# A change to a kernel

A Trainium2 kernel in raw Bass. Each change is traced through the code before it is run; then its result is given, and at the end why.

## The inputs

From the reference program:

~~~python
D_MODEL = 2048
BATCH = 1
SEQ = 256
DEPTH = 2
D_FOURIER = D_MODEL // 2
FOURIER_GROUPS = 8
FOURIER_GROUP_DIM = D_FOURIER // FOURIER_GROUPS
V_HEAD_DIM = 128
D_ATTN = D_MODEL // 2
N_HEADS = D_ATTN // V_HEAD_DIM
QK_NOPE_DIM = 128
QK_ROPE_DIM = 64
QK_HEAD_DIM = QK_NOPE_DIM + QK_ROPE_DIM
Q_LORA_RANK = D_MODEL // 4
KV_LORA_RANK = D_MODEL // 8
D_MIX = D_FOURIER + D_ATTN
IN_SPLITS = (D_FOURIER, D_FOURIER, Q_LORA_RANK, KV_LORA_RANK, QK_ROPE_DIM, D_ATTN)
D_IN = sum(IN_SPLITS)
ROPE_THETA = 10000.0
Q_BLOCK = 128
NORM_EPS = 1e-6
DEEPNORM_ALPHA = (2 * DEPTH) ** 0.25
DEEPNORM_BETA = (8 * DEPTH) ** -0.25
EPS = 1e-6
POOL_WINDOWS = (2, 4, 8, 16)
POOL_GROUPS = len(POOL_WINDOWS)
POOL_WIDTH = D_MODEL // 2
POOL_GC = POOL_WIDTH // POOL_GROUPS
DSA_HEADS = 16
DSA_HEAD_DIM = 64
DSA_WIDTH = DSA_HEADS * DSA_HEAD_DIM
IDX_HEADS = 16
IDX_DIM = 64
DSA_MAX_TOPK = 256
SWA_Q_HEADS = 32
SWA_KV_HEADS = 4
SWA_HEAD_DIM = 64
SWA_WIDTH = SWA_Q_HEADS * SWA_HEAD_DIM
def setup_inputs(seed=0):
    out = dict(first_inputs(seed))
    for name, value in second_inputs(seed + 1).items():
        if name != "x":
            out[name + "_2"] = value
    return out
def setup_inputs(seed=0):
    import zlib
    import numpy as np
    out = dict(_drawn_inputs(seed))
    spreads = {}
    factors = {'b_ada': 4.751,
     'q_norm': 8.0,
     'w_q_b': 3.031,
     'kv_norm': 8.0,
     'even_norm_2': 3.85,
     'even_pool_scale_2': 8.0,
     'even_q_gain_2': 8.0,
     'even_k_gain_2': 8.0,
     'odd_norm_2': 8.0,
     'odd_q_gain_2': 8.0,
     'odd_k_gain_2': 8.0,
     'odd_sinks_2': 34.63}
    for name, (base, spread) in spreads.items():
        noise = np.random.default_rng([zlib.crc32(name.encode()), seed]).standard_normal(out[name].shape)
        drawn = base * np.exp(spread * noise) if base else spread * noise
        out[name] = jnp.asarray(drawn.astype(out[name].dtype))
    for name, factor in factors.items():
        out[name] = (out[name] * factor).astype(out[name].dtype)
    return out
~~~

## The kernel

This version passes the check below. Parts that the changes do not touch are left out, as marked.

~~~python
import math
from collections import Counter
from contextlib import ExitStack
import numpy as np
import concourse.bass as bass
from concourse import mybir
F32 = mybir.dt.float32
F32R = mybir.dt.float32r
I32 = mybir.dt.int32
ALU = mybir.AluOpType
ACT = mybir.ActivationFunctionType
AX = mybir.AxisListType
D = 2048
S = 256
KT = D // 128
# ... lines 16 to 21 left out
NSTG = 9
EXTRA = 9
NSPLIT = 4
# ... lines 25 to 30 stand in the diff
    0, 4096, 6144, 8192, 8448, 8704, 8832, 10368, 11136, 11904, 12288, 12672, 13056)
K3, V3, KS3 = 8192, 9216, 11904
YE = [(UU, UU + 1024), (UU, UU + 1024), (MP, IQ + 768), (4096, 5120)]
PT2X = dict(even=(IQ, IQ + 384), odd=(V3 + 512, KS3 + 512))
PLACE = dict(qn=16, kvn=24, ps=28, en=36, on=52, even_q_gain_2=68, even_k_gain_2=69, odd_q_gain_2=70, odd_k_gain_2=71)
NV = 72
class Free:
    def __init__(self, bufs):
        self.free = [(b, ()) for b in bufs]
    def get(self):
# ... lines 41 to 46 stand in the diff
        self.count = Counter()
        self.active, self.queued = [], []
        self.jobs = []
        self.banks = Free([0, 1])
        self.pairs = Free([0, 1, 2])
        self.tmps = Free([0, 1])
        self.his = Free(range(NSPLIT))
        self.stgs = Free(range(NSTG + EXTRA))
# ... lines 55 to 71 left out
        self.gate = [None] * 4
        self.gate_free = [None] * 4
        self.h_free = self.z_free = self.zw = self.mod_free = None
        self.ar = ()
        self.mm_last = self.ln_in = self.later = self.pool_mm = self.toep = None
        self.ss = None
    def tick(self, name, by=1):
        self.count[name] += by
        return (name, self.count[name])
    def step(self, kind, **s):
        self.order.append((kind, s))
        return s
# ... lines 84 to 88 left out
    def start(self, gen):
        self.queued.append(gen)
# ... lines 91 to 98 left out
    def drain(self, done=None):
# ... lines 100 to 113 left out
    def pair_put(self, n, *signals):
        if n == 2:
            self.banks.put(2, *signals)
            self.banks.put(3, *signals)
        else:
            self.pairs.put(n, *signals)
    def prep(self, job):
        slot, free = self.stgs.get()
        while not self.starting and slot >= NSTG:
            self.retired.extend(free)
            slot, free = self.stgs.get()
# ... lines 125 to 131 stand in the diff
            a, b = self.tick("hi"), self.tick("lo")
            self.step("split", slot=slot, n=job["n"], hi=hi, ld=ld, hfree=hfree, hi_done=a)
            job["split"] = b
        elif job["mode"] == "ada":
            job["dve"](job)
    def run(self):
        n = len(self.jobs)
        held, weights = [], 0
        for i in range(n + AHEAD):
            job = self.jobs[i] if i < n else dict(mode=None)
# ... lines 142 to 166 left out
    def group(self, cols, units, post, pre=None, late=None, early=None):
        g = {}
        n = sum(c[2] for c in cols)
        for q in range(8):
            src, at = [], 0
# ... lines 172 to 174 left out
            def body(job, q=q):
                if q == 0:
                    g["pair"], g["free"] = self.pairs.get()
                tok = self.tick("mm")
                here = early is not None and q < 2
                self.step("mm", q=q, early=early if here else None, pair=g["pair"], free=g["free"] if q == 0 else (), split=job["split"],
                          hi=job["hi"], slot=job["slot"], units=units, h=[self.y_early[q]] * 2 if here else [self.h[2 * q], self.h[2 * q + 1]],
                          h_hi=[self.h_hi[2 * q], self.h_hi[2 * q + 1]] if job.get("fresh") else None)
                self.his.put(job["hi"], tok)
                self.stgs.put(job["slot"], tok)
                g["mm"] = tok
                self.mm_last = tok
            def done():
                free = post(g["pair"], g["mm"])
                if callable(free):
                    self.later = lambda: self.pair_put(g["pair"], *free())
                else:
# ... lines 192 to 197 stand in the diff
        for q in range(nq):
            def body(job, q=q):
                free = ()
                if q == 0:
                    g["pair"], free = self.pairs.get()
                tok = self.tick("mm")
                self.step("direct", q=q, nk=nk, pair=g["pair"], free=free, ld=job["ld"], split=job.get("split"), lat=Tk["lat"],
                          hi=job.get("hi"), slot=job["slot"], units=units, base=base)
                if split:
                    self.his.put(job["hi"], tok)
                self.stgs.put(job["slot"], tok)
                g["mm"] = tok
            def done():
                free = post(g["pair"], g["mm"])
                self.pair_put(g["pair"], *free)
            self.jobs.append(dict(mode="split" if split else "raw", src=src(q), n=sum(x[1] for x in src(q)), mm=body, pre=pre if q == 0 else None,
                                  post=done if q == nq - 1 else None))
    def ada(self, l, c0, n):
        st, out = {}, []
        per = 1024 // n
        for q in range(KT // per):
            def body(job, q=q):
                free = ()
                if q == 0:
                    st["a"], free = self.accs.get()
                    st["t"] = [None, None]
                prev = list(st["t"])
                for i in range(per):
                    st["t"][i] = self.tick("ada")
                self.step("ada", slot=job["slot"], per=per, n=n, q=q, a=st["a"], free=free, prev=prev, ld=job["ld"])
                self.stgs.put(job["slot"], st["t"][per - 1])
# ... lines 229 to 258 left out
                def body(job, q=q, half=half):
                    if half == 0:
                        st["shift"] = job
                        if q == 0:
                            st["bank"], st["free"] = self.now(self.banks)
                        return
                    other = st["shift"]
                    mm = self.tick("adap_mm")
                    self.step("adap", q=q, bank=st["bank"], free=st["free"] if q == 0 else (),
                              slots=[other["slot"], job["slot"]], ld=[other["ld"], job["ld"]])
                    self.stgs.put(other["slot"], mm)
                    self.stgs.put(job["slot"], mm)
                    st["mm"] = mm
                    if q == KT // 2 - 1:
                        st["a"], afree = self.accs.get()
                        st["ev"] = self.tick("adap_out")
                        self.step("adap_out", bank=st["bank"], mm=mm, a=st["a"], free=afree)
                        self.banks.put(st["bank"], st["ev"])
# ... lines 277 to 300 left out
    def ln(self, x, post=None):
# ... lines 302 to 315 left out
    def post_norm(self, l):
# ... lines 317 to 326 left out
        self.ar = (tk[3],)
        self.h_free = self.mm_last
        return self.step("post_norm", **s)
# ... lines 330 to 356 stand in the diff
            hh, c = self.tick("h_hi"), self.tick("h_lo")
            self.step("y_split", q=q, y=[self.y[2 * q], self.y[2 * q + 1]], last=last if early is not None else (last,), hh=hh,
                      early=early)
# ... lines 360 to 370 stand in the diff
    def out_post(self, l, g):
        def post(pair, mm):
            free = []
            for t in range(2):
                a = self.tick("out_in")
                free.append(a)
                s = dict(l=l, g=g, t=t, pair=pair, mm=mm)
                if l < 2:
                    i, ifree = self.now(self.tmps)
                    x, st = self.tick("out_x"), self.tick("out_stat")
                    self.step("out", tmp=i, tfree=ifree, gate=self.gate[g], prod=a, sum=x, **s)
                    self.gate_free[g] = a
                    self.tmps.put(i, x)
                    self.x[t, g] = st
                elif l == 2:
                    i, ifree = self.now(self.tmps)
                    sq = self.tick("sumsq")
                    self.step("out", tmp=i, tfree=ifree, done=a, **s)
                    self.tmps.put(i, sq)
                    self.x[t, g] = sq
                else:
                    self.step("out", done=a, **s)
                    self.x[t, g] = a
            return free
        return post
    def w_out(self, l, w):
# ... lines 397 to 403 stand in the diff
                    if l == 2:
                        self.toep = self.tick("toep_landed", 96)
                        self.step("toep_windowed", logits=("sm_logit", self.count["sm_logit"]), pool=self.pool_mm)
            self.group([(w, g * 512, 512)], B2, self.out_post(l, g), late=late, early=l)
    def mla(self, l):
        w = f"w_in{l}"
        Tk, arf = {}, []
# ... lines 411 to 414 left out
        def raw_post(first, n):
            def post(pair, mm):
                free = []
                if l == 0 and first == 0:
                    arf.extend(self.retired)
                    arf.extend(t for slot, toks in self.stgs.free for t in toks if slot >= NSTG)
                for b in range(n):
                    c, a = self.tick("raw"), self.tick("raw_sq")
                    self.step("raw_out", pair=pair, b=b, o=(first + b) * S, mm=mm, free=tuple(arf), raw=c)
                    Tk["sq", first + b], Tk["raw", first + b] = a, c
                    free += [c]
                if first == 4:
                    a = self.tick("kr_out")
                    self.step("kr_out", pair=pair, mm=mm, free=tuple(arf))
                    free.append(a)
                    self.start(rope(KR, a, "kr"))
                    self.start(latents())
                return free
# ... lines 433 to 475 left out
            def post(pair, mm):
                a = self.tick("u_out")
                self.step("u_out", pair=pair, mm=mm, j=j, free=tuple(arf))
                Tk["u", j] = a
                for g in range(4 * j, 4 * j + 4):
                    self.start(fourier(g))
                return [a]
# ... lines 483 to 518 left out
        def q_post(g):
            def post(pair, mm):
                a, c = self.tick("q_out"), self.tick("qr_out")
                self.step("q_out", pair=pair, mm=mm, g=g, free=tuple(arf))
                Tk["q", 2 * g] = Tk["q", 2 * g + 1] = a
                self.start(rope(QR + g * S, c, ("qr", g)))
                return [a, c]
            return post
# ... lines 527 to 535 left out
            def post(pair, mm):
                a, c = self.tick("k_out"), self.tick("v_out")
                self.step("kv_out", pair=pair, mm=mm, g=g, free=tuple(arf), lat=Tk["lat"])
                Tk["k", 2 * g] = Tk["k", 2 * g + 1] = a
                Tk["v", g] = c
                self.start(heads(2 * g))
                if g == 3:
                    self.pbuf.put(3, mm)
                return [a, c]
# ... lines 545 to 547 left out
        def heads(h):
# ... lines 549 to 572 left out
            for n in range(2):
# ... lines 574 to 578 left out
                i, ifree = yield from self.take(self.ptbuf)
# ... lines 580 to 589 left out
                a = self.tick("av")
# ... lines 591 to 600 stand in the diff
            yield
        ((b0, f0), (b1, f1)), bufs = yield from self.take_two(self.banks, self.rbuf)
        mm = self.tick("sm_mm")
        self.step("sm_mm", layer=kind, h=h, banks=[b0, b1], free=[f0, f1], q=qtok, k=ktok)
        yield
        L, nm, nmx, ss, es, ex, d = ([None, None] for _ in range(7))
# ... lines 607 to 638 left out
        mm = self.tick("sv_mm")
# ... lines 640 to 647 left out
    def head_rinv(self, nb, qbase, qtoks, v, out):
        b, fr = yield from self.take(self.banks)
        mm = None
        for k in range(nb):
            while not self.sqbuf.free or ("q", k) not in qtoks:
                yield
            i, ifree = self.sqbuf.get()
            a = self.tick("qsq")
            self.step("qsq", buf=i, bfree=ifree, src=qbase + k * S, q=qtoks["q", k])
            yield
            yield
            mm = self.tick("qsum")
            self.step("qsum", bank=b, free=fr, k=k, nb=nb, buf=i, a=a)
            self.sqbuf.put(i, mm)
            yield
        n = 4 * nb
        a = self.tick("rinv_in")
        self.step("rinv_in", bank=b, n=n, v=v, mm=mm)
        self.banks.put(b, a)
        yield
        y, t = self.small(n), self.small(n)
        self.step("rinv_y", n=n, v=v, y=y, t=t, a=a)
        ry = self.tick("rinv_y")
        yield
        self.step("rinv", n=n, v=v, y=y, ry=ry)
        out["t"] = self.tick("rinv")
    def k_norm(self, parts, sq, raw, gq, gk, Tk, second=False):
# ... lines 675 to 703 left out
    def even(self):
        w, l = "even_w_in", 2
        Tk, arf = {}, []
        def begin():
            arf.extend(self.ar)
            Tk["mp"], Tk["pw"] = self.tick("mp_landed", 16), self.tick("pw_landed", 16)
# ... lines 710 to 724 stand in the diff
            self.start(value_iw(vi))
            self.start(self.k_norm([(256, K2, IK2)], [k1], [k2], "even_q_gain_2", "even_k_gain_2", Tk, True))
            self.start(scores())
            return [k2, vi]
        def value_iw(vi):
            b, fr = yield from self.take(self.banks)
            mm = self.tick("vi_mm")
            self.step("vi_mm", bank=b, free=fr, vi=vi)
            yield
# ... lines 734 to 741 stand in the diff
                yield
            for h in range(0, 16, 2):
                ((b0, f0), (b1, f1)), bufs = yield from self.take_two(self.banks, self.rbuf)
# ... lines 745 to 747 left out
                L, a = [None, None], [None, None]
# ... lines 749 to 766 left out
            for h in range(0, 16, 2):
# ... lines 768 to 781 stand in the diff
                a = self.tick("p_out")
                self.step("p_out", pair=pair, mm=mm, j=j, free=free)
                Tk["p", j] = a
                for g in (2 * j, 2 * j + 1):
                    self.start(pooling(g))
                return [a]
# ... lines 788 to 806 left out
        def q_rinv():
# ... lines 808 to 817 stand in the diff
        Tk, arf, tm = {}, [], {}
        qr = [{} for _ in range(4)]
        def begin():
            arf.extend(self.ar)
# ... lines 822 to 824 left out
        def kv_post(pair, mm):
            r = [self.tick("k3_out") for _ in range(2)]
            s = [self.tick("k3_sq") for _ in range(2)]
            self.step("k3_out", pair=pair, mm=mm, free=tuple(arf), r=r)
            self.start(self.k_norm(parts, s, r, "odd_q_gain_2", "odd_k_gain_2", Tk))
            Tk["v"] = self.tick("v3_out")
# ... lines 831 to 844 stand in the diff
            while ("k", 1) not in Tk:
                yield
# ... lines 847 to 856 stand in the diff
        del self.jobs[n0:]
        out, e = [], 0
        for i, j in enumerate(body):
            due = some * (i + 1) / n1 if i < n1 else some + (len(extra) - some) * (i + 1 - n1) / (len(body) - n1)
# ... lines 861 to 886 left out
    def whole(self):
# ... lines 888 to 890 left out
        first, rest = self.jobs[0:24], self.jobs[24:]
# ... lines 892 to 933 left out
        for c0 in (2 * D, 2 * D + 1024):
            ex += self.ada(0, c0, 1024)
        for c0 in (0, 1024, D, D + 1024):
# ... lines 937 to 944 left out
        for c0 in (2 * D, 2 * D + 1024):
# ... lines 946 to 952 left out
        def norm3():
            self.ar = (self.mm_last,)
            self.h_free = self.mm_last
            self.rms(self.x[1, 3], None, 8)
        self.lead(norm3, lambda qs: self.transposed("on", None, qs), self.odd)
        self.w_out(3, "odd_w_out")
# ... lines 959 to 966 stand in the diff
UKV3 = [unit("A", 0, n * S, n * 128) for n in range(2)] + [unit("B", 1, t * S, 256, 256, t) for t in range(2)]
UKV = [unit("A", 0, 0, 0), unit("A", 0, S, 256), unit("B", 1, 0, 128, 256, 0), unit("B", 1, S, 128, 256, 1)]
# ... lines 969 to 971 left out
    def wait_ge(self, signal):
        if signal is None:
            return
        name, v = signal
        if self.passed.get(name, 0) < v:
            self.passed[name] = v
            self.eng.wait_ge(SEM[name], v)
    def wait_all(self, signals):
        for s in signals:
            self.wait_ge(s)
SEM = {}
def build(nc, A):
    with ExitStack() as ctx:
        def sb(name, shape, dt=F32):
            return ctx.enter_context(nc.sbuf_tensor(name, shape, dt))
# ... lines 987 to 994 left out
        with ExitStack() as same:
            stg = [same.enter_context(nc.sbuf_tensor(f"stg{i}", [128, 2, 512], F32)) for i in range(NSTG)]
            AR = same.enter_context(nc.sbuf_tensor("AR", [128, 14080], F32))
        wlo = [sb(f"wlo{i}", [128, 2, 512], F32R) for i in range(NSTG)]
# ... lines 999 to 1006 stand in the diff
        GT = sb("GT", [128, D])
        AC = sb("AC", [128, D])
        TMP = [sb(f"TMP{i}", [128, 512]) for i in range(2)]
        for whole, tiles in ((AR, stg), (ARL, wlo)):
# ... lines 1011 to 1028 left out
        MOD = sb("MOD", [128, 32])
# ... lines 1030 to 1036 left out
        PM = [ctx.enter_context(nc.psum_tensor(f"PM{i}", [128, 512], F32)) for i in range(4)]
        PB = [ctx.enter_context(nc.psum_tensor(f"PB{i}", [128, 512], F32)) for i in range(4)]
        PM += PB[2:4]
        scr = nc.dram_tensor("r_scratch", [64, 384], F32, kind="Internal").ap()
        cst = A["consts"]
        XN = Z[:, :, :].rearrange("p k s -> p (k s)").rearrange("p (t n) -> p t n", t=2)
        weights = {f"w_ada{l}": A["w_ada"][l] for l in range(2)}
# ... lines 1044 to 1048 left out
        def ar(o, n):
            return AR[:, o:o + n]
# ... lines 1051 to 1056 left out
            return ARL[:, at:at + 512].rearrange("p (k s) -> p k s", k=2)
        def bcast(ap, n):
# ... lines 1059 to 1064 stand in the diff
            t = stg[s["slot"]]
            return t[:, i, :] if s["per"] == 2 else t[:, :, :].rearrange("p k n -> p (k n)")
# ... lines 1067 to 1087 left out
        def sync(e):
            q = Queue(e)
            e.dma_start(ROWS[0:16, :], A["c"].rearrange("a (k p) -> (a k) p", p=128)).then_inc(SEM["c_landed"], 16)
            e.dma_start(IDN[:, :], cst[:, 0:128]).then_inc(SEM["c_landed"], 16)
            for t in range(2):
                e.dma_start(X[:, t, :], A["x"][0, t * 128:(t + 1) * 128, :]).then_inc(SEM["x_landed"], 16)
            for kind, s in plan.order:
                if kind == "load":
# ... lines 1096 to 1102 stand in the diff
                            dst = stg[slot][:, :, :].rearrange("p k n -> p (k n)")
                            src = weights[w][k * 128:(k + 1) * 128, c0:c0 + n]
                        e.dma_start(dst, src).then_inc(SEM[f"landed{slot}"], 16)
            q.wait_ge(("out_landed", 128))
            q.wait_ge(("scr_landed", 32))
        def gpsimd(e):
            q = Queue(e)
            e.dma_start(BRW[:, :], A["b_ada"].rearrange("l (b p) -> (l b) p", p=128)).then_inc(SEM["brw_landed"], 16)
            for dst, src in (
# ... lines 1112 to 1115 left out
                e.dma_start(dst, src).then_inc(SEM["const_landed"], 16)
            for place, n, src in (("qn", 8, A["q_norm"]), ("kvn", 4, A["kv_norm"]), ("ps", 8, A["even_pool_scale_2"]),
                                  ("en", 16, A["even_norm_2"]), ("on", 16, A["odd_norm_2"])):
                at = PLACE[place]
                e.dma_start(ROWS[at:at + n, :], src.rearrange("l (b p) -> (l b) p", p=128)).then_inc(SEM["rows_landed"], 16)
            for name in ("even_q_gain_2", "even_k_gain_2", "odd_q_gain_2", "odd_k_gain_2"):
                at = PLACE[name]
                for h in range(2):
                    src = cst[0:1, 4608:4672] if name.startswith("even") and h == 0 else A[name]
                    e.dma_start(ROWS[at:at + 1, 64 * h:64 * h + 64], src).then_inc(SEM["rows_landed"], 16)
            e.dma_start(AR[0:1, 512:768].bitcast(I32), A["positions"]).then_inc(SEM["pos_landed"], 16)
            e.dma_start(AR[0:32, 384:416], A["rel_bias_2"]).then_inc(SEM["rel_landed"], 16)
            e.dma_start(SNK[:, :], bass.AP(A["odd_sinks_2"].tensor, 0, [[0, 128], [1, 32]])).then_inc(SEM["rel_landed"], 16)
            def toeplitz(dst, h0, n):
                src = bass.AP(scr.tensor, h0 * 384, [[1, 128], [384, n], [1, 256]])
                e.dma_start(dst.rearrange("p (h j) -> p h j", h=n), src).then_inc(SEM["toep_landed"], 16)
            for kind, s in plan.order:
                if kind == "setup":
                    q.wait_ge(("buckets", 1))
                    e.dma_start(scr[0:32, :], AR[0:32, 896:1280]).then_inc(SEM["scr_landed"], 16)
                    q.wait_ge(("buckets", 2))
                    e.dma_start(scr[32:64, :], AR[0:32, 2560:2944]).then_inc(SEM["scr_landed"], 16)
                elif kind == "mla_begin":
                    q.wait_all(s["free"])
                    e.dma_start(ar(FM, 1024).rearrange("p (g d) -> p g d", g=8),
                                A["w_fmix"][s["l"]].rearrange("g c d -> c g d")).then_inc(SEM["fm_landed"], 16)
                elif kind == "ln_load":
                    q.wait_ge(s["scores"])
                    for o, v in ((0, A["ln_g"]), (D, A["ln_b"])):
                        src = bass.AP(v.tensor, s["l"] * D, [[0, 128], [1, D]])
                        e.dma_start(ar(o, D), src).then_inc(SEM["ln_landed"], 16)
# ... lines 1147 to 1165 left out
        def tensor(e):
# ... lines 1167 to 1169 left out
            def mm(out, l, r, start, stop):
                return e.matmul(out, l, r, start=start, stop=stop, skip_group_check=True)
            for kind, s in plan.order:
                if "bank" in s and kind != "setup":
                    B = PB[s["bank"]]
                if kind == "mm":
                    q.wait_all(s["free"])
                    q.wait_ge(s["split"])
                    H, L = whi[s["hi"]], wlo[s["slot"]]
                    ins = None
                    for kk in range(2) if s["h_hi"] else ():
                        k = 2 * s["q"] + kk
                        q.wait_ge(s["h_hi"][kk])
# ... lines 1183 to 1194 left out
                    for kk in range(2) if s["h_hi"] else ():
                        k = 2 * s["q"] + kk
                        q.wait_ge(s["h"][kk])
# ... lines 1198 to 1206 left out
                    for kk in () if s["h_hi"] else range(2):
                        k = 2 * s["q"] + kk
                        q.wait_ge(s["h"][kk])
                        opened = set()
                        for u in s["units"]:
# ... lines 1212 to 1220 left out
                            else:
                                out = b[:, u["off"]:u["off"] + u["n"]]
                                tk = slice(u["t"] * 128, u["t"] * 128 + 128)
# ... lines 1224 to 1229 stand in the diff
                    q.wait_ge(s["ld"])
                    q.wait_ge(s["lat"])
                    W = stg[s["slot"]]
# ... lines 1233 to 1249 left out
                elif kind == "direct":
                    q.wait_all(s["free"])
                    q.wait_ge(s["split"])
# ... lines 1253 to 1510 left out
        def scalar(e):
# ... lines 1512 to 1514 left out
            def act(out, x, f=ACT.Copy, **k):
                return e.activation(out, x, f, **k)
            for kind, s in plan.order:
# ... lines 1518 to 1539 left out
                elif kind == "trans":
# ... lines 1541 to 1567 left out
                    else:
                        q.wait_ge(s["aff"])
                        q.wait_ge(s["h_free"])
                        act(Hh[:, 2 * s["q"]:2 * s["q"] + 2, :], two(TMP[s["tmp"]][:, :])).then_inc(SEM["h_hi"], 1)
                elif kind == "xn":
                    cols = slice(512 * s["c"], 512 * s["c"] + 512)
# ... lines 1574 to 1588 left out
                elif kind == "post_norm":
                    q.wait_ge(s["z_free"])
                    for n in range(4):
                        t, cols = n // 2, slice(1024 * (n % 2), 1024 * (n % 2) + 1024)
# ... lines 1593 to 1599 stand in the diff
                    sl = slice(2 * s["q"], 2 * s["q"] + 2)
                    q.wait_all(s["y"])
                    q.wait_all(s["last"])
                    act(y_place(s, 0), Z[:, sl, :]).then_inc(SEM["h_hi"], 1)
                elif kind == "out" and s["l"] == 2:
                    t, g = s["t"], s["g"]
                    q.wait_ge(s["done"])
                    q.wait_all(s["tfree"])
# ... lines 1608 to 1616 left out
                elif kind == "kr_out":
                    q.wait_ge(s["mm"])
                    q.wait_all(s["free"])
                    act(ar(KR, S), P1[:, 0:S]).then_inc(SEM["kr_out"], 1)
# ... lines 1621 to 1683 left out
                elif kind == "qsq":
                    q.wait_ge(s["q"])
                    q.wait_all(s["bfree"])
                    act(ar(SQ2 + s["buf"] * 512, S), ar(s["src"], S), ACT.Square).then_inc(SEM["qsq"], 1)
                elif kind == "iq_out":
                    q.wait_ge(s["mm"])
                    q.wait_all(s["free"])
                    for m in range(2):
                        act(ar(s["dst"] + 2 * m * S, 512), (P0, P1)[m][:, :]).then_inc(SEM[s["sig"]], 1)
# ... lines 1693 to 1701 stand in the diff
                    act(rbuf(s["buf"]), B[:, 0:384], ACT.Relu, scale=0.125).then_inc(SEM["idx_relu"], 1)
                elif kind == "p_out":
                    q.wait_ge(s["mm"])
                    q.wait_all(s["free"])
                    dst = AC[:, s["j"] * 1024:(s["j"] + 1) * 1024].rearrange("p (g t n) -> p g t n", g=2, t=2)
# ... lines 1707 to 1725 left out
        def vector(e):
            q = Queue(e)
            own = [0]
            def seen(ins):
                own[0] += 1
                ins.then_inc(SEM["ve"], 1)
                return ("ve", own[0])
# ... lines 1733 to 1794 left out
            for kind, s in plan.order:
# ... lines 1796 to 1803 left out
                    e.tensor_tensor(wlo[s["slot"]][:, :, 0:n], stg[s["slot"]][:, :, 0:n], whi[s["hi"]][:, :, 0:n].bitcast(F32),
                                    ALU.subtract).then_inc(SEM["lo"], 1)
# ... lines 1806 to 1892 left out
                elif kind == "xn":
                    cols = slice(512 * s["c"], 512 * s["c"] + 512)
# ... lines 1895 to 1904 left out
                elif kind == "post_norm":
# ... lines 1906 to 1908 left out
                    for t in range(2):
# ... lines 1910 to 1912 left out
                        for o in (0, 1024):
                            x = X[:, t, o:o + 1024]
# ... lines 1915 to 1920 stand in the diff
                    q.wait_ge(s["pr"])
                    q.wait_all(s["z"])
                    stt(zz, T[:, :], 0.5, zz, ALU.mult, ALU.mult).then_inc(SEM["gate_y"], 1)
# ... lines 1924 to 1929 left out
                elif kind == "out":
# ... lines 1931 to 1933 left out
                    if s["l"] < 2:
                        T = TMP[s["tmp"]]
                        q.wait_ge(s["gate"])
                        q.wait_all(s["tfree"])
# ... lines 1938 to 1940 left out
                        stt(x, x, ALPHA, T[:, :], ALU.mult, ALU.add).then_inc(SEM["out_x"], 1)
# ... lines 1942 to 1945 left out
                elif kind == "raw_out":
# ... lines 1947 to 1949 left out
                    e.tensor_copy(ar(RAW + s["o"], S), (P0, P1)[b // 2][:, (b % 2) * S:(b % 2 + 1) * S]).then_inc(SEM["raw"], 1)
                elif kind == "rope":
# ... lines 1952 to 1954 left out
                    q.wait_all(s["tfree"])
                    e.tensor_tensor(T[:, 0:S], B[:, 0:S], SIN[:, :], ALU.mult).then_inc(SEM["rope_sin"], 1)
# ... lines 1957 to 1959 left out
                    e.tensor_tensor(dst, dst, T[:, 0:S], ALU.add).then_inc(SEM["rope"], 1)
# ... lines 1961 to 1972 left out
                        ins = e.tensor_scalar(TMP[s["tmp"]][:, c * 128:(c + 1) * 128], IDN[:, :], y[:, c:c + 1], None, ALU.mult)
# ... lines 1974 to 2071 left out
                elif kind == "kn_diag":
# ... lines 2073 to 2081 left out
                    q.wait_all(s["tfree"])
                    for c in range(4):
                        ins = e.tensor_scalar(TMP[s["tmp"]][:, c * 128:(c + 1) * 128], IDN[:, :], y[:, c:c + 1], None, ALU.mult)
# ... lines 2085 to 2091 left out
                    q.wait_ge(a)
                    e.tensor_scalar(k, k, VEC[:, g2:g2 + 1], None, ALU.mult).then_inc(SEM["kn"], 1)
# ... lines 2094 to 2100 stand in the diff
                    q.wait_all(s["free"])
                    e.tensor_copy(two(ar(V2, 128)), pv[:, :, 0:64]).then_inc(SEM["v2"], 1)
                    e.tensor_scalar(two(RIW[:, 0:32]), pv[:, :, 64:80], 0.25, None, ALU.mult).then_inc(SEM["iw"], 1)
                elif kind == "idx_acc":
                    h, L, acc = s["h"], rbuf(s["buf"]), ar(SCO, 384)
# ... lines 2106 to 2143 left out
                elif kind == "k3_out":
                    q.wait_ge(s["mm"])
                    q.wait_all(s["free"])
                    for n in range(2):
                        e.tensor_copy(ar(K3 + n * S, S), P0[:, n * S:(n + 1) * S]).then_inc(SEM["k3_out"], 1)
# ... lines 2149 to 2224 left out
~~~

## The check

Each version is built for the chip and then run in the instruction-level simulator with its race detector on. The run must end, and the outputs must be finite and agree with the reference within bounds. A version can fail by a data race, a semaphore race, a deadlock, NaN or inf, wrong values, a read of memory that it has not written, or a refusal by the build. The simulator fills memory that was never written with NaN and refuses most reads of bytes that still belong to an earlier tile. The race detector takes semaphore waits and drains, with what follows from them, as order. Queue order serves between TensorE's matmuls and transposes, except in the row-tile case below; on another engine it does not order a compute instruction's write after an earlier compute instruction's read, whatever the distance. It also counts as data races, when nothing orders them, two engines on one PSUM bank and 32-partition quadrant, reads included; two matmuls from different row tiles of one tiling mode into one bank and quadrant; and two Pool instructions in which different Q7 cores both read or both write the same 16 partitions, the cores being counted from each operand's start partition. A wait on an engine's compute instruction covers its earlier compute instructions. Most reads of SBUF or PSUM bytes last written under another tensor's name are refused, padding included.

## Change 1, to the kernel above

~~~diff
--- before.py
+++ after.py
@@ -25,6 +25,7 @@
 AHEAD = 3
 WINDOW = 6
 SLACK = 4
+NARROW = (0,)
 QT, QR, KN, VV, KR, UU, PP, PT, LAT, FM = 0, 2048, 3072, 5120, 7168, 7424, 9472, 10496, 11520, 13056
 RAW, SQ = 3072, 4608
 T0, IQ, Q2, K2, IK2, V2, MP, RR, PT2, SCO, VI, MSK, SQ2 = (
@@ -41,6 +42,9 @@
         return self.free.pop(0)
     def put(self, b, *signals):
         self.free.append((b, signals))
+def unit(kind, bk, off, c0, n=128, t=0):
+    return dict(kind=kind, bk=bk, off=off, c0=c0, n=n, t=t)
+WIDE2 = [unit("A", j, 0, j * 128) for j in range(2)]
 class Plan:
     def __init__(self):
         self.order = []
@@ -125,7 +129,7 @@
         job["slot"] = slot
         ld = self.tick(f"landed{slot}", 16 * len(job["src"]))
         job["ld"] = ld
-        self.step("load", slot=slot, src=job["src"], free=free)
+        self.step("load", slot=slot, src=job["src"], nk=job.get("nk", 2), free=free)
         if job["mode"] == "split":
             hi, hfree = self.his.get()
             job["hi"] = hi
@@ -192,6 +196,34 @@
                     self.pair_put(g["pair"], *free)
             self.jobs.append(dict(mode="split", src=src, n=n, mm=body, pre=pre if q == 0 else late if q == 3 else None,
                                   post=done if q == 7 else None))
+    def wide(self, w, c0, post, cols=None, units=WIDE2):
+        g = {}
+        nk = 4 if cols is None else 2
+        for q in range(KT // nk):
+            if cols is None:
+                src, n = [(0, 256, w, nk * q, c0)], 512
+            else:
+                src, n = [], 0
+                for (w, c, m) in cols:
+                    src.append((n, m, w, nk * q, c))
+                    n += m
+            def body(job, q=q):
+                if q == 0:
+                    g["pair"], g["free"] = self.pairs.get()
+                tok = self.tick("mm")
+                self.step("wide", q=q, nk=nk, pair=g["pair"], free=g["free"] if q == 0 else (), split=job["split"], hi=job["hi"],
+                          slot=job["slot"], units=units, h=[self.h[nk * q + i] for i in range(nk)])
+                self.his.put(job["hi"], tok)
+                self.stgs.put(job["slot"], tok)
+                g["mm"] = tok
+                self.mm_last = tok
+            def done():
+                free = post(g["pair"], g["mm"])
+                if callable(free):
+                    self.later = lambda: self.pair_put(g["pair"], *free())
+                else:
+                    self.pair_put(g["pair"], *free)
+            self.jobs.append(dict(mode="split", nk=nk, src=src, n=n, mm=body, post=done if q == KT // nk - 1 else None))
     def direct(self, split, nk, src, units, base, post, Tk, pre=None):
         g = {}
         nq = nk // 2
@@ -330,27 +362,38 @@
     def gate_post(self, l, blocks):
         def post(pair, mm):
             if blocks[-1] == KT - 1:
-                self.y_split(range(2, 6), mm)
+                self.y_split(range(2, blocks[0] // 2), mm)
                 return lambda: gate(pair, mm)
             free = gate(pair, mm)
-            if blocks[0] == 8:
+            if blocks[-1] == 11:
                 self.y_early = [self.y_split((q,), (("sm_mm", self.count["sm_mm"]), ("pw_mm", self.count["pw_mm"]),
                                                     ("idx_mm", self.count["idx_mm"]), ("fw_mm", self.count["fw_mm"]),
                                                     ("fs_mm", self.count["fs_mm"])), l) for q in range(2)]
             return free
         def gate(pair, mm):
             free = []
-            for j in range(2):
+            for j in range(len(blocks) // 2):
                 b0 = blocks[2 * j]
                 self.drain(lambda: self.z[b0] is not None and self.z[b0 + 1] is not None)
                 i, ifree = self.now(self.tmps)
                 th, pr, y = self.tick("gate_tanh"), self.tick("gate_in"), self.tick("gate_y")
-                self.step("gate", b0=b0, tmp=i, tfree=ifree, pair=pair, j=j, mm=mm, th=th, pr=pr, z=[self.z[b0], self.z[b0 + 1]])
+                fold = self.tick("fold") if len(blocks) == 2 else None
+                self.step("gate", b0=b0, fold=fold, tmp=i, tfree=ifree, pair=pair, j=j, mm=mm, th=th, pr=pr, z=[self.z[b0], self.z[b0 + 1]])
                 free.append(pr)
                 self.tmps.put(i, y)
                 self.y[b0] = self.y[b0 + 1] = y
+            if fold:
+                free.append(fold)
             return free
         return post
+    def gates(self, l, w, c0, c1):
+        for b in range(0, KT, 4):
+            c = c0 + 128 * b if b < 8 else c1 + 128 * (b - 8)
+            if l in NARROW:
+                self.group([(w, c, 512)], A4, self.gate_post(l, list(range(b, b + 4))))
+            else:
+                for i in (0, 2):
+                    self.wide(w, c + 128 * i, self.gate_post(l, [b + i, b + i + 1]))
     def y_split(self, qs, last, early=None):
         c = None
         for q in qs:
@@ -360,11 +403,11 @@
             if early is None:
                 self.h[2 * q] = self.h[2 * q + 1] = c
         return c
-    def y_rest(self):
+    def y_rest(self, qs):
         self.drain()
         self.pbuf.free = [f for f in self.pbuf.free if f[0] != 3]
         self.later()
-        c = self.y_split((6, 7), None)
+        c = self.y_split(qs, None)
         self.z_free = c
         for k in range(KT):
             self.z[k] = None
@@ -397,7 +440,7 @@
         for g in range(4):
             def late(g=g):
                 if g == 0:
-                    self.y_rest()
+                    self.y_rest((6, 7) if l in NARROW else (7,))
                     if l < 2:
                         self.ln_in = self.tick("ln_landed", 32)
                         self.step("ln_load", l=l, scores=("score_mm", self.count["score_mm"]))
@@ -591,10 +634,7 @@
                 self.step("av", h=h + n, bank=b, mm=mm, zw=self.zw)
                 self.banks.put(b, a)
                 self.z[8 + h + n] = a
-        for g in range(2):
-            self.group([(w, 1024 + g * 512, 512)], A4, self.gate_post(l, list(range(4 * g, 4 * g + 4))))
-        for g in range(2):
-            self.group([(w, 2880 + g * 512, 512)], A4, self.gate_post(l, list(range(8 + 4 * g, 12 + 4 * g))))
+        self.gates(l, w, 1024, 2880)
         return begin
     def softmax_heads(self, kind, h, Tk, qtok, ktok, ttok, rq, mask, zb):
         while "t" not in rq:
@@ -710,15 +750,20 @@
             Tk["T"] = self.toep = self.tick("toep_landed", 16)
             self.step("even_begin", free=tuple(arf), x=self.x[1, 3])
         qr = {}
-        def iq_post(j):
+        def iq_post(pair, mm):
+            for m in range(2):
+                Tk["iq", m] = self.tick("iq_out")
+            self.step("iq_out", pair=pair, mm=mm, dst=IQ, free=tuple(arf), sig="iq_out")
+            return [Tk["iq", 1]]
+        def iq_wide(j):
             def post(pair, mm):
-                for m in range(2):
-                    Tk["iq", 2 * j + m] = self.tick("iq_out")
-                self.step("iq_out", pair=pair, mm=mm, dst=IQ + 4 * j * S, free=tuple(arf), sig="iq_out")
-                return [Tk["iq", 2 * j + 1]]
+                Tk["iq", j] = self.tick("iq_wide")
+                self.step("q_wide", pair=pair, mm=mm, dst=IQ + 2 * j * S, free=tuple(arf), sig="iq_wide")
+                return [Tk["iq", j]]
             return post
-        for j in range(2):
-            self.group([(w, 4224 + j * 512, 512)], A4, iq_post(j))
+        self.group([(w, 4224, 512)], A4, iq_post)
+        for j in (2, 3):
+            self.wide(w, 4224 + j * 256, iq_wide(j))
         def ik_post(pair, mm):
             k2, k1, vi = self.tick("ik_out"), self.tick("ik_sq"), self.tick("vi_out")
             self.step("ik_out", pair=pair, mm=mm, free=tuple(arf), k2=k2)
@@ -734,8 +779,8 @@
             Tk["v"], Tk["iw"] = self.tick("v2"), self.tick("iw")
             self.step("vi", bank=b, mm=mm, free=tuple(arf))
             self.banks.put(b, Tk["iw"])
-        self.group([(w, 5248, 64), (w, 3072, 128), (w, 5312, 16)],
-                   [unit("A", 0, 0, 0), unit("A", 1, 0, 128, 80)], ik_post)
+        self.wide(w, None, ik_post, [(w, 5248, 64), (w, 3072, 128), (w, 5312, 16)],
+                  [unit("A", 0, 0, 0), unit("A", 1, 0, 128, 80)])
         def scores():
             last = None
             while ("k", 0) not in Tk or "iw" not in Tk:
@@ -768,14 +813,13 @@
                 self.start(self.softmax_heads("even", h, Tk, Tk["q", h // 2], Tk["k", 0], [Tk["T"]] * 2, qr, c, 8 + h // 2))
         def q_post(j):
             def post(pair, mm):
-                for m in range(2):
-                    a = self.tick("q2_out")
-                    Tk["q", 4 * j + 2 * m] = Tk["q", 4 * j + 2 * m + 1] = a
-                self.step("iq_out", pair=pair, mm=mm, dst=Q2 + 4 * j * S, free=tuple(arf), sig="q2_out")
+                a = self.tick("q2_out")
+                Tk["q", 2 * j] = Tk["q", 2 * j + 1] = a
+                self.step("q_wide", pair=pair, mm=mm, dst=Q2 + 2 * j * S, free=tuple(arf), sig="q2_out")
                 return [a]
             return post
-        for j in range(2):
-            self.group([(w, 2048 + j * 512, 512)], A4, q_post(j))
+        for j in range(4):
+            self.wide(w, 2048 + j * 256, q_post(j))
         def p_post(j):
             def post(pair, mm):
                 free = [x for f in self.accs.free for x in f[1]]
@@ -808,10 +852,7 @@
             self.start(self.head_rinv(8, Q2, Tk, 32, qr))
         for j in range(2):
             self.group([(w, j * 512, 512)], B2, p_post(j), pre=q_rinv if j == 0 else None)
-        for j in range(2):
-            self.group([(w, 1024 + j * 512, 512)], A4, self.gate_post(l, list(range(4 * j, 4 * j + 4))))
-        for j in range(2):
-            self.group([(w, 3200 + j * 512, 512)], A4, self.gate_post(l, list(range(8 + 4 * j, 12 + 4 * j))))
+        self.gates(l, w, 1024, 3200)
         return begin
     def odd(self):
         w, l = "odd_w_in", 3
@@ -831,14 +872,15 @@
             self.step("v3_out", pair=pair, mm=mm, free=tuple(arf))
             return [r[-1], Tk["v"]]
         self.group([(w, 2048, 512)], UKV3, kv_post)
-        def q_post(j):
+        def q_post(i):
             def post(pair, mm):
-                for m in range(2):
-                    a = self.tick("q3_out")
-                    Tk["q", 4 * j + 2 * m] = Tk["q", 4 * j + 2 * m + 1] = a
-                self.step("iq_out", pair=pair, mm=mm, dst=IQ + 4 * j * S, free=tuple(arf), sig="q3_out")
-                self.start(self.head_rinv(4, IQ + 4 * j * S, {("q", k): Tk["q", 4 * j + k] for k in range(4)}, 80 + 16 * j, qr[j]))
-                self.start(heads(j))
+                a, j = self.tick("q3_out"), i // 2
+                Tk["q", 2 * i] = Tk["q", 2 * i + 1] = a
+                self.step("q_wide", pair=pair, mm=mm, dst=IQ + 2 * i * S, free=tuple(arf), sig="q3_out")
+                if i % 2:
+                    self.start(self.head_rinv(4, IQ + 4 * j * S, {("q", k): Tk["q", 4 * j + k] for k in range(4)}, 80 + 16 * j,
+                                              qr[j]))
+                    self.start(heads(j))
                 return [a]
             return post
         def heads(j):
@@ -847,10 +889,9 @@
             for h in range(8 * j, 8 * j + 8, 2):
                 self.start(self.softmax_heads("odd", h, Tk, Tk["q", h // 2], Tk["k", h // 16], [tm[h], tm[h + 1]], qr[j], None,
                                               h // 2))
-        for j in range(4):
-            self.group([(w, j * 512, 512)], A4, q_post(j))
-        for j in range(4):
-            self.group([(w, 2560 + j * 512, 512)], A4, self.gate_post(l, list(range(4 * j, 4 * j + 4))))
+        for i in range(8):
+            self.wide(w, i * 256, q_post(i))
+        self.gates(l, w, 2560, 2560 + 1024)
         return begin
     def interleave(self, n0, extra, n1, some):
         body = self.jobs[n0:]
@@ -959,8 +1000,6 @@
         self.run()
         self.drain()
         return self
-def unit(kind, bk, off, c0, n=128, t=0):
-    return dict(kind=kind, bk=bk, off=off, c0=c0, n=n, t=t)
 A4 = [unit("A", j // 2, (j % 2) * S, j * 128) for j in range(4)]
 B2 = [unit("B", t, 0, 0, 512, t) for t in range(2)]
 UQ = [unit("A", 0, 0, 0), unit("A", 0, S, 128), unit("A", 1, 0, 256)]
@@ -999,8 +1038,8 @@
         ARL = sb("ARL", [128, 14080], F32R)
         whi = [sb(f"whi{i}", [128, 2, 512], F32R) for i in range(NSPLIT)]
         X = sb("X", [128, 2, D])
-        Hh = sb("Hh", [128, KT, S], F32R)
-        Hl = sb("Hl", [128, KT, S], F32R)
+        H2 = sb("H2", [128, KT, 2, S], F32R)
+        Hh, Hl = H2[:, :, 0, :], H2[:, :, 1, :]
         with ExitStack() as same:
             Z = same.enter_context(nc.sbuf_tensor("Z", [128, KT, S], F32))
         ZL = sb("ZL", [128, KT, S], F32R)
@@ -1059,6 +1098,8 @@
             return bass.AP(ap.tensor, ap.offset, [list(ap.ap[0]), [0, n]])
         def two(t):
             return t.rearrange("p (t n) -> p t n", t=2)
+        def by_four(tile):
+            return tile[:, :, :].rearrange("p k (j n) -> p (k j) n", j=2)
         def acc_of(s, i):
             return AC[:, s["a"] * 1024 + i * s["n"]:s["a"] * 1024 + (i + 1) * s["n"]]
         def staged(s, i):
@@ -1096,7 +1137,10 @@
                     slot = s["slot"]
                     q.wait_all(s["free"])
                     for (at, n, w, k, c0) in s["src"]:
-                        if n <= 512:
+                        if s["nk"] == 4:
+                            dst = by_four(stg[slot])
+                            src = weights[w][k * 128:(k + 4) * 128, c0:c0 + n].rearrange("(k p) n -> p k n", p=128)
+                        elif n <= 512:
                             dst = stg[slot][:, :, at:at + n]
                             src = weights[w][k * 128:(k + 2) * 128, c0:c0 + n].rearrange("(k p) n -> p k n", p=128)
                         else:
@@ -1224,6 +1268,20 @@
                                 mm(out, xh[:, kk, tk], wh, first, False)
                                 mm(out, xh[:, kk, tk], wl, False, False)
                                 ins = mm(out, xl[:, kk, tk], wh, False, k == KT - 1)
+                    ins.then_inc(SEM["mm"], 1)
+                elif kind == "wide":
+                    q.wait_all(s["free"])
+                    q.wait_ge(s["split"])
+                    H, L = whi[s["hi"]], wlo[s["slot"]]
+                    if s["nk"] == 4:
+                        H, L = by_four(H), by_four(L)
+                    for kk in range(s["nk"]):
+                        k = s["nk"] * s["q"] + kk
+                        q.wait_ge(s["h"][kk])
+                        for u in s["units"]:
+                            b, cols = PM[2 * s["pair"] + u["bk"]], slice(u["c0"], u["c0"] + u["n"])
+                            mm(b[0:u["n"], :], H[:, kk, cols], H2[:, k, :, :].rearrange("p j s -> p (j s)"), k == 0, False)
+                            ins = mm(b[0:u["n"], 0:S], L[:, kk, cols], Hh[:, k, :], False, k == KT - 1)
                     ins.then_inc(SEM["mm"], 1)
                 elif kind == "direct" and s["split"] is None:
                     q.wait_all(s["free"])
@@ -1593,7 +1651,7 @@
                         q.wait_ge(s["out"][n])
                         act(XN[:, t, cols], X[:, t, cols], ACT.Square, accum_out=sm(s["ss"] + n, 1)).then_inc(SEM["sumsq"], 1)
                 elif kind == "gate":
-                    q.wait_ge(s["mm"])
+                    q.wait_ge(s["fold"] or s["mm"])
                     q.wait_all(s["tfree"])
                     act(TMP[s["tmp"]][:, :], (P0, P1)[s["j"]][:, :], ACT.Tanh, scale=0.5).then_inc(SEM["gate_tanh"], 1)
                 elif kind == "y_split":
@@ -1693,9 +1751,6 @@
                 elif kind == "ik_out":
                     q.wait_ge(s["k2"])
                     act(ar(SQ2 + 256, S), ar(K2, S), ACT.Square).then_inc(SEM["ik_sq"], 1)
-                    q.wait_ge(s["mm"])
-                    q.wait_all(s["free"])
-                    act(AR[0:80, VI:VI + S], P1[0:80, 0:S]).then_inc(SEM["vi_out"], 1)
                 elif kind == "idx_relu":
                     q.wait_ge(s["mm"])
                     q.wait_all(s["bfree"])
@@ -1915,6 +1970,10 @@
                             stt(x, x, y[:, t:t + 1], ar(D + o, 1024), ALU.mult, ALU.add).then_inc(SEM["post_norm"], 1)
                 elif kind == "gate":
                     pb, T, b0 = (P0, P1)[s["j"]], TMP[s["tmp"]], s["b0"]
+                    if s["fold"]:
+                        q.wait_ge(s["mm"])
+                        q.wait_ge(seen(e.tensor_tensor(P0[:, 0:S], P0[:, 0:S], P0[:, S:2 * S], ALU.add)))
+                        e.tensor_tensor(P0[:, S:2 * S], P1[:, 0:S], P1[:, S:2 * S], ALU.add).then_inc(SEM["fold"], 1)
                     zz = Z[:, b0:b0 + 2, :].rearrange("p k n -> p (k n)")
                     q.wait_ge(s["th"])
                     stt(T[:, :], T[:, :], 1.0, pb[:, :], ALU.add, ALU.mult).then_inc(SEM["gate_in"], 1)
@@ -2094,7 +2153,15 @@
                 elif kind == "ik_out":
                     q.wait_ge(s["mm"])
                     q.wait_all(s["free"])
-                    e.tensor_copy(ar(K2, S), P0[:, 0:S]).then_inc(SEM["ik_out"], 1)
+                    e.tensor_tensor(ar(K2, S), P0[:, 0:S], P0[:, S:2 * S], ALU.add).then_inc(SEM["ik_out"], 1)
+                    e.tensor_tensor(AR[0:80, VI:VI + S], P1[0:80, 0:S], P1[0:80, S:2 * S], ALU.add).then_inc(SEM["vi_out"], 1)
+                elif kind == "q_wide":
+                    q.wait_ge(s["mm"])
+                    q.wait_all(s["free"])
+                    for m in range(2):
+                        P = (P0, P1)[m]
+                        ins = e.tensor_tensor(ar(s["dst"] + m * S, S), P[:, 0:S], P[:, S:2 * S], ALU.add)
+                    ins.then_inc(SEM[s["sig"]], 1)
                 elif kind == "vi":
                     pv = two(B[:, 0:S])
                     q.wait_ge(s["mm"])
~~~

### Trace

1. The diff, in order.
- `NARROW = (0,)`; `unit` moves up; `WIDE2` is two "A" units, in banks 0 and 1 of a pair.
- `load` gains `nk`. New `wide`: 256 columns by four k-tiles per job, or a `cols` list with nk=2.
- `gate_post`: the y_split range, early trigger and loop count depend on `blocks`; new semaphore `fold`. New `gates`. `y_rest` takes `qs`.
- Even: first iq group stays, the rest becomes wide (`iq_wide`); ik and q become wide. Odd: eight wide q groups. All gates go through `gates`.
- `Hh`, `Hl` become views of `H2` [128,16,2,256].
- Engines: four-tile load, `wide` matmuls, VectorE adds for `fold`, `ik_out`, `q_wide`; `vi_out` moves from ScalarE to VectorE.

2. Do the staged bytes match? With nk=4, `src=[(0,256,w,4q,c0)]`, n=512. `by_four(stg)` turns [128,2,512] into [128,4,256], row i at element 256i. The source is rows `k*128:(k+4)*128`, also [128,4,256]. The VectorE split covers `[:, :, 0:512]`, all 1024 elements. Trips q=0,1,3 use k=0..3, 4..7, 12..15. The ik form has widths 64+128+16=208, nk=2, eight jobs, and takes the `n <= 512` branch. Jobs without nk default to 2. The layouts agree.

3. Do job counts move under `self.jobs[0:24]` and `interleave`? Two wides make 2×4=8 jobs, as did one 512-column group. The ik form keeps 8. Positions and totals are unchanged. Each first group of even and odd is still `group`, so the `fresh`/`h_hi` path stays there. The body of `lead` is left out.

4. PSUM accumulation. At k=0, `mm(b[0:n,:], H, H2[:,0] as 512, True, False)` starts all 512 columns; then `mm(b[0:n,0:S], L, Hh, False, ...)` adds to columns 0..255. At k=7 both add. At k=15 the last product has stop=True, and stop has no effect on the bits. The skill's PSUM page says `first_mm` clears bits over the bank and written quadrants; the two units lie in separate banks, so neither clears the other's. For n=80 only rows 0..79 are read. The halves hold Wh·xh+Wl·xh and Wh·xl: the same three products as before. Moving width 512 and fp32 output of 2 KiB fit one bank.

5. `H2` readers and writers. Its size, 16·2·256·4=32 KiB, equals the old two tensors. `Hh[:, 2q:2q+2, :]` is [128,2,256] with row step 512, matching `two(TMP)`. Wide waits `s["h"][kk]`, the lo signal, before the read; the printed group path waits the same signal before using both halves. For q=0, nk=4 that is h[0..3]. Nothing is read before being written under the name H2.

6. Overwriting Hh with y. Narrow: blocks[0]=12 gives range(2,6), then (6,7), as before. Wide: the final blocks are [14,15], giving range(2,7), then (7,). y[12], y[13] were set by the [12,13] post, which ran earlier. `last=mm` is the token of the final wide group, so all Hh reads are behind it. `y_early` fires at [10,11] for y[0..3]. `y_rest((7,))` runs after `later()` has issued the gate for 14 and 15. Every q is covered once.

7. The fold. VectorE waits mm, writes `P0[:,0:S]`, and waits its own `seen` signal. Only then does it write `P0[:,S:2S]`, which the first add read. Is the write after read ordered? Yes, by that `q.wait_ge(seen(...))`. The second half reads P1 alone. ScalarE waits `s["fold"] or s["mm"]`, then tanh reads P0; VectorE waits `th` before reading P0 again. Thus the two engines never meet in a bank. The pair is freed on `pr` and `fold`. One tick, one increment. With j=0 only, pb=P0 holds [block b0 | block b0+1], matching `Z[:, b0:b0+2]`. Narrow leaves fold None and skips this.

8. Are the new operands legal? `tensor_tensor(P0[:,0:S], P0[:,0:S], P0[:,S:2S], ALU.add)` has two PSUM tensor inputs, as do the P1 add, `q_wide` and `ik_out`. The skill's PSUM page says a VectorE instruction may take at most one PSUM tensor input; given two, the chip reads the second as zeros and raises no error. On such a machine Wh·xl is lost from every wide result. This one does not close on code: the rule is broken. What it would cost: the second half is only the product with the low part of x, a float32r residue, while the main product and Wl·xh stay in the first half. The result is finite and near. Whether the simulator models the zero read, and whether the bounds notice the loss, is not printed. The page's own measurement reports no error, so a refusal is not shown either. The fp32 output in PSUM is a legal 4-byte write.

9. `q_wide`. It waits mm and `arf`, writes two 256-column blocks, and increments once on the second. Even: j=0..3, destination `Q2+512j`, keys 2j, 2j+1, up to 7. Odd: i=0..7, keys up to 15; at i=1 rinv for j=0 uses keys 0..3, all set; at i=7, j=3 uses 12..15. ScalarE's `qsq` waits `s["q"]`, so moving the producer to VectorE is covered. iq: the group sets keys 0,1 at IQ..IQ+1023; wides j=2,3 set keys 2,3 at IQ+1024 and IQ+1536, columns 4736 and 4992. The old key width is kept.

10. `ik_out`. The removed ScalarE waits on mm and free went with its P1 read. VectorE performs both waits before both adds; ScalarE's square waits `k2`, which follows them. The pair is released on k2 and vi, both after their reads. The `vi` consumer receives the vi_out signal as `vi=vi`.

11. Names and deadlock. `fold` and `iq_wide` need semaphores; the line filling `SEM` is left out. Pair use is one get and one put per wide, with at most one held in `later`, as before. Gates drain z of two blocks at a time, all of whose generators have been started. No cycle appears.

12. Weighing. Layout, accumulation, order and counts close. The riskiest new access is the double PSUM read in the fold and in `q_wide`; its ordering closes at `q.wait_ge(s["mm"])` and the `seen` wait, but its legality does not. If the zero read is modelled, only a small correction term is lost, so wrong values are possible without being certain; a refusal comes next. No race, deadlock or unwritten read was found. The forecast is a pass, held with little confidence.

Verdict before the run: it passes the check (chance of passing: 56 in 100).

### Result

The version was refused by the build.

~~~text
AssertionError: tensor_tensor: in0 and in1 cannot both be in PSUM; an instruction reads at most one non-scalar input from PSUM (copy one to SBUF first)
  line 2289, in kernel: build(nc, args)
  line 2226, in build: @block.vector
  line 2228, in _: vector(e)
  line 1975, in vector: q.wait_ge(seen(e.tensor_tensor(P0[:, 0:S], P0[:, 0:S], P0[:, S:2 * S], ALU.add)))
~~~

## Trying a fix

Step 8 found this fault. Line 1975, the first fold add, is the refused `tensor_tensor`: in0 `P0[:, 0:S]` and in1 `P0[:, S:2 * S]` both lie in PSUM. The P1 fold add, `ik_out` and `q_wide` repeat it; each needs one half copied to SBUF first.

~~~diff
--- before.py
+++ after.py
@@ -1973,6 +1973,9 @@
                     if s["fold"]:
                         q.wait_ge(s["mm"])
-                        q.wait_ge(seen(e.tensor_tensor(P0[:, 0:S], P0[:, 0:S], P0[:, S:2 * S], ALU.add)))
-                        e.tensor_tensor(P0[:, S:2 * S], P1[:, 0:S], P1[:, S:2 * S], ALU.add).then_inc(SEM["fold"], 1)
+                        q.wait_all(s["tfree"])
+                        e.tensor_copy(T[:, 0:S], P0[:, S:2 * S])
+                        q.wait_ge(seen(e.tensor_copy(T[:, S:2 * S], P1[:, S:2 * S])))
+                        e.tensor_tensor(P0[:, 0:S], P0[:, 0:S], T[:, 0:S], ALU.add)
+                        e.tensor_tensor(P0[:, S:2 * S], P1[:, 0:S], T[:, S:2 * S], ALU.add).then_inc(SEM["fold"], 1)
                     zz = Z[:, b0:b0 + 2, :].rearrange("p k n -> p (k n)")
                     q.wait_ge(s["th"])
@@ -2154,12 +2157,17 @@
                     q.wait_ge(s["mm"])
                     q.wait_all(s["free"])
-                    e.tensor_tensor(ar(K2, S), P0[:, 0:S], P0[:, S:2 * S], ALU.add).then_inc(SEM["ik_out"], 1)
-                    e.tensor_tensor(AR[0:80, VI:VI + S], P1[0:80, 0:S], P1[0:80, S:2 * S], ALU.add).then_inc(SEM["vi_out"], 1)
+                    e.tensor_copy(ar(K2, S), P0[:, S:2 * S])
+                    q.wait_ge(seen(e.tensor_copy(AR[0:80, VI:VI + S], P1[0:80, S:2 * S])))
+                    e.tensor_tensor(ar(K2, S), P0[:, 0:S], ar(K2, S), ALU.add).then_inc(SEM["ik_out"], 1)
+                    e.tensor_tensor(AR[0:80, VI:VI + S], P1[0:80, 0:S], AR[0:80, VI:VI + S], ALU.add).then_inc(SEM["vi_out"], 1)
                 elif kind == "q_wide":
                     q.wait_ge(s["mm"])
                     q.wait_all(s["free"])
                     for m in range(2):
-                        P = (P0, P1)[m]
-                        ins = e.tensor_tensor(ar(s["dst"] + m * S, S), P[:, 0:S], P[:, S:2 * S], ALU.add)
+                        ins = e.tensor_copy(ar(s["dst"] + m * S, S), (P0, P1)[m][:, S:2 * S])
+                    q.wait_ge(seen(ins))
+                    for m in range(2):
+                        dst = ar(s["dst"] + m * S, S)
+                        ins = e.tensor_tensor(dst, (P0, P1)[m][:, 0:S], dst, ALU.add)
                     ins.then_inc(SEM[s["sig"]], 1)
                 elif kind == "vi":
~~~

Each add now has one PSUM and one SBUF input. The fold borrows `T` after `tfree`, and its `seen` wait orders both copies before the adds and before P0's second half is overwritten; ScalarE's tanh waits `fold` before it writes `T`. The other copies use their own destinations after `free`, so no space is added. The extra `ve` counts come from the local counter. Faults in left-out consumers, or wrong values that the refusal hid, remain the risk. Chance of passing: 81 in 100.

The patched version passed the check.

The run confirms that one PSUM and one SBUF input per add is accepted and that the sums agree within the bounds; the patched version was not run on a chip. The patch cures the fault and keeps every wide group. VectorE now waits for `tfree` before the fold and makes two extra copies in each fold, `ik_out` and `q_wide`. The fold, `ik_out` and `q_wide` hunks were only run together.

## Why change 1 failed

The deciding rule is on the Trainium skill's PSUM page, and the builder asserts it: one VectorE instruction takes at most one tensor input from PSUM. Before the change these lines kept to it. Each result stood complete in its own PSUM columns, so `iq_out` (on ScalarE) and `ik_out` were plain evacuations with one PSUM input, and `gate` read the bank as it stood.

The trace in hindsight. Step 8 went wrong in its conclusion. It found the line and the rule, and wrote that this point "does not close on code: the rule is broken". It then argued that "a refusal is not shown either", and step 12 forecast a pass. What was assumed without a check is that a broken operand rule could slip through the build, although the check's own description lists a refusal by the build as a failure. No hidden line was involved.

The page says that the hardware raises no error, and the message shows that the builder refuses the form. These concern different stages and do not conflict.

Step 8's estimate that only a small term would be lost decided nothing, since the build never finished. Step 12 ranked wrong values ahead of a refusal; the order was the reverse. The counts in steps 3 and 6 hold on recounting: eight jobs per 512 columns, and `range(2, 7)` followed by `(7,)`. The patched version leaves both as they were, and it passed.

To carry over. When a change adds or alters a VectorE instruction, count its tensor inputs that lie in PSUM, pointer scalars and the inputs of the PSUM page's `MATCH_VALUE_LOAD` + `FIND_INDEX_8` and `MATCH_VALUE_LOAD` + `MATCH_REPLACE_8` pairs left aside: at most one may. Two slices of one bank count as two inputs, and no wait makes them legal; this build refused such a `tensor_tensor`.
